# A change to a kernel

A Trainium2 kernel in raw Bass. Each change is traced through the code before it is run; then its result is given, and at the end why.

## The inputs

From the reference program:

~~~python
D_MODEL = 1024
BATCH = 1
SEQ = 128
DEPTH = 1
DEC_BATCH = 1
DEC_SEQ = 512
PAST_LEN = 128
GRID_W = 64
EPS = 1e-6
D_A = D_MODEL // 4
NH_A = 4
HD_A = D_A // NH_A
CHUNK = 128
D_B = D_MODEL // 2
HD_B = 64
NH_B = D_B // HD_B
NA_WIN_R = 8
NA_WIN_C = 16
ATTN_SCALE = HD_B ** -0.5
D_C = D_MODEL - D_A - D_B
SSM_CH = 16
SSM_G = D_C // SSM_CH
SSM_P = 64
DT_MIN = 0.001
DT_MAX = 0.1
D_IN = 2 * D_A + 3 * D_B + D_C
IN_SPLITS = (2 * D_A, 2 * D_A + D_B, 2 * D_A + 2 * D_B, 2 * D_A + 3 * D_B)
N_EXPERTS = 64
TOP_K = 8
N_EXP_GROUPS = 8
TOPK_GROUPS = 4
D_EXPERT = 256
D_SHARED = 256
ROUTE_SCALE = 2.5
MOE_BLOCK = 128
kernel_name = 'hybrid_prefix_diffusion_step'
~~~

The reference program's inputs, by name, type and shape:

~~~text
x_prompt: float32 [1, 128, 1024]
x_sample: float32 [1, 512, 1024]
cache_k: float32 [1, 1, 128, 8, 64]
cache_v: float32 [1, 1, 128, 8, 64]
state_ssm_re: float32 [1, 1, 2, 16, 64]
state_ssm_im: float32 [1, 1, 2, 16, 64]
c: float32 [1, 1024]
c_ctx: float32 [1024]
g_pre_mix: float32 [1, 1024]
g_post_mix: float32 [1, 1024]
g_pre_ffn: float32 [1, 1024]
g_post_ffn: float32 [1, 1024]
w_ada: float32 [1, 1024, 6144]
b_ada: float32 [1, 6144]
w_in: float32 [1, 1024, 2304]
w_out: float32 [1, 1024, 1024]
sgu_g: float32 [1, 256]
w_sp: float32 [1, 4, 128, 128]
b_sp: float32 [1, 4, 128]
rpb: float32 [1, 8, 15, 31]
ssm_a_re: float32 [1, 2, 16, 64]
ssm_a_im: float32 [1, 2, 16, 64]
ssm_log_dt: float32 [1, 2, 16]
ssm_b_re: float32 [1, 2, 16, 64, 16]
ssm_b_im: float32 [1, 2, 16, 64, 16]
ssm_c_re: float32 [1, 2, 16, 16, 64]
ssm_c_im: float32 [1, 2, 16, 16, 64]
ssm_d: float32 [1, 256]
w_glu: float32 [1, 256, 256]
b_glu: float32 [1, 256]
w_router: float32 [1, 1024, 64]
b_router: float32 [1, 64]
w_e_gate: float32 [1, 64, 1024, 256]
w_e_up: float32 [1, 64, 1024, 256]
w_e_down: float32 [1, 64, 256, 1024]
w_s_gate: float32 [1, 1024, 256]
w_s_up: float32 [1, 1024, 256]
w_s_down: float32 [1, 256, 1024]
~~~

## The kernel

This version passes the check below. Parts that the changes do not touch are left out, as marked.

~~~python
from contextlib import ExitStack
import numpy as np
import concourse.bass as bass
from concourse import mybir
F32 = mybir.dt.float32
BF16 = mybir.dt.bfloat16
I32 = mybir.dt.int32
ALU = mybir.AluOpType
ACT = mybir.ActivationFunctionType
AX = mybir.AxisListType
P = 128
D = 1024
KD = D // P
LAT, CTX = 512, 128
TOK = LAT + CTX
NT = TOK // P
# ... lines 17 to 30 left out
G, NS, CH = 16, 64, 16
GD = 2 * G
Q = 8
CL, CC = LAT // Q, CTX // Q
NC = CL + CC
SL = CL + 1 + CC + 1
NR = SL - 1
# ... lines 38 to 43 left out
MAXB = TOK // SB
# ... lines 45 to 63 left out
        self.sem, self.n = sem, 0
# ... lines 65 to 71 left out
def project(nc, k, a):
    bank, ring, hT, ident = k.bank, k.ring, k.hT, k.ident
    scope = ExitStack()
    sem = k.scoped_sem(scope)
    sb = k.scoped(scope)
# ... lines 77 to 80 left out
    pt = [sb(f"part{i}", [P, 512]) for i in range(2)]
# ... lines 82 to 105 left out
    Dg = sb("Dg", [CH, G, CH])
# ... lines 107 to 111 left out
    A, B = k.ring[3], k.mixed_flat[:, 0:GD * P]
# ... lines 113 to 143 left out
    def qk(what, js):
        return [(what, (j, part)) for j in js for part in range(2)]
# ... lines 146 to 152 left out
    at = {job: n for n, job in enumerate(jobs)}
# ... lines 154 to 156 left out
    before = {what: [w for w, z in loads if z == slot and use_of[w] == use_of[what] - 1] for what, slot in loads}
# ... lines 158 to 163 left out
    def _(sp):
        for v, c in enumerate((a["c_ctx"].rearrange("(p k) -> p k", k=KD), a["c"][0].rearrange("(p k) -> p k", k=KD))):
# ... lines 166 to 187 left out
        for i, prm in enumerate((a["ssm_a_re"], a["ssm_a_im"])):
# ... lines 189 to 193 left out
        for tile, pair in ((bre_im, (a["ssm_b_re"], a["ssm_b_im"])), (bim_re, (a["ssm_b_im"], a["ssm_b_re"]))):
            for h, prm in enumerate(pair):
                s5_load(tile[:, h * NS * CH:(h + 1) * NS * CH], prm[0].rearrange("d g p c -> (d g) (p c)"))
        for i, (top, low) in enumerate(((a["ssm_c_re"], a["ssm_c_im"]), (a["ssm_c_im"], a["ssm_c_re"]))):
            for h, prm in enumerate((top, low)):
# ... lines 199 to 235 left out
        sp.dma_start(k.rotD[0], A[:, 0:GD * SL]).then_inc(rot_out, 16)
        sp.dma_start(k.rotD[1], B[:, 0:GD * SL]).then_inc(rot_out, 16)
# ... lines 238 to 250 left out
    def _(pool):
# ... lines 252 to 280 left out
        def fetch(c):
            part = slice(512 * c, 512 * c + 512)
            pool.dma_start(brow[:, c % 2, :], a["b_ada"][0][part].partition_broadcast(2)).then_inc(row_in[c % 2], 16)
            if c // 2 in group_gain:
                half = slice((c % 2) * 512, (c % 2) * 512 + 512)
# ... lines 286 to 307 left out
    def _(act):
# ... lines 309 to 329 left out
        for n, (kind, i) in enumerate(jobs):
# ... lines 331 to 354 left out
            elif kind == "xT":
                t, h = i
                act.activation(hT[:, 4 * h:4 * h + 4, t * P:(t + 1) * P],
# ... lines 358 to 360 left out
            elif kind in "qk":
                j, part = i
                dst = k.qT if kind == "q" else k.kT
                tok = slice(0, LAT) if part == 0 else slice(LAT, TOK)
                dst, src = dst[:, j, tok], src[:, 0:(LAT, CTX)[part]]
                if kind == "q" and part == 0:
# ... lines 367 to 383 left out
            elif kind == "pc":
                act.activation(pct[i], src[:, 0:D_C], ACT.Copy).then_inc(acc_taken, 1)
                act.wait_ge(acc_taken, n + 1)
                act.dma_start(k.pcD[i * P:(i + 1) * P, :], pct[i]).then_inc(k.pc_sent, 16)
# ... lines 388 to 391 left out
    def _(dve):
# ... lines 393 to 405 left out
        for vec, tok in ((1, slice(0, LAT)), (0, slice(LAT, TOK))):
            for kk in range(KD):
                ts(hT[:, kk, tok], hT[:, kk, tok], modT[:, 1, kk, vec:vec + 1], modT[:, 0, kk, vec:vec + 1],
# ... lines 409 to 428 left out
        for part in (PI_HI, PI_MID, PI_LO):
            v(stt(ph[:, :], turns[:, :], -part, ph[:, :], ALU.mult, ALU.add))
        ts(ph[:, :], ph[:, :], 3.1415925, -3.1415925, ALU.min, ALU.max).then_inc(trig_arg, 1)
        dve.wait_ge(c_t, 1)
        for i, dst in enumerate((C1, C2)):
# ... lines 434 to 459 left out
        for src, xp, wp in ((pr, xpr, wpr), (pim, xpi, wpi)):
            cp(xp[:, :, G:GD], src[:, 0:Q, G:GD])
            cp(wp[:, :, 0:G], src[:, 1:Q + 1, 0:G])
            for s in range(Q):
                cp(xp[:, s, 0:G], src[:, Q - 1 - s, 0:G])
                last = cp(wp[:, s, G:GD], src[:, Q - s, G:GD])
# ... lines 466 to 489 left out
        def matrix(powers_r, powers_i, m1, m2, op):
            for d in range(2):
                g = slice(d * G, (d + 1) * G)
                w = slice(d * G * P, (d + 1) * G * P)
                va, vb = (z.rearrange("p (g s c) -> p s g c", g=G, c=CH) for z in (A[:, w], B[:, w]))
                shape = [P, Q, G, CH]
# ... lines 496 to 502 left out
        for g in range(G):
# ... lines 504 to 509 left out
        cp(kF[:, :, :], bank[5][:, 0:G * CH].rearrange("p (g c) -> p g c", c=CH))
        v(cp(kB[:, :, :], bank[6][:, 0:G * CH].rearrange("p (g c) -> p g c", c=CH)))
        v(tt(kB[0:CH], kB[0:CH], Dg[:, :, :], ALU.add))
        tt(kB[0:CH], kB[0:CH], bank[3][0:CH, 0:G * CH].rearrange("p (g c) -> p g c", c=CH), ALU.add).then_inc(K_taken, 1)
# ... lines 514 to 521 left out
        cosT, sinT = (z[:, 0:GD * SL].rearrange("p (g i) -> p g i", i=SL) for z in (A, B))
        spare = [z[:, GD * SL:GD * (SL + CL // 2)] for z in (A, B)]
        dve.memset(cosT[:, :, 0:1], 1.0)
        v(dve.memset(sinT[:, :, 0:1], 0.0))
        n = 1
        while n <= CL:
# ... lines 528 to 531 left out
            c_lo, s_lo, c_hi, s_hi = cosT[:, :, 0:m], sinT[:, :, 0:m], cosT[:, :, n:n + m], sinT[:, :, n:n + m]
# ... lines 533 to 541 left out
        cp(cosT[:, :, CL + 1:SL], cosT[:, :, 0:CC + 1])
        cp(sinT[:, :, CL + 1:SL], sinT[:, :, 0:CC + 1]).then_inc(rot_ready, 1)
        gate = slice(D_A, 2 * D_A)
# ... lines 545 to 585 left out
    def _(pe):
# ... lines 587 to 607 left out
        def turned_sum(c):
            pe.wait_ge(acc_taken, at[("ada", c)] + 1)
            g, lane = c // 2, slice(64 * (c % 2), 64 * (c % 2) + 64)
# ... lines 611 to 635 left out
        for t in range(NT):
            if t == 2:
# ... lines 638 to 648 left out
                for i, out in enumerate((bank[6], bank[4])):
# ... lines 650 to 653 left out
            for kk in range(KD):
                if t in (0, CTX_T):
                    pe.wait_ge(h_ready, kk + 1 + (KD if t else 0))
                last = pe.matmul(out[:, :], lhsT=hT[:, kk, t * P:(t + 1) * P], rhs=w[:, kk, :],
# ... lines 658 to 666 left out
        def s5_turned(part):
            if part == 0:
                pe.wait_ge(X_ready, 1)
            for n in (2 * part, 2 * part + 1):
# ... lines 671 to 676 left out
        def s5_kernels(g0):
            if g0 == 0:
                pe.wait_ge(XT_taken, GD // 4)
            for g in range(g0, g0 + G // 4):
                col = slice(g * CH, (g + 1) * CH)
                pe.matmul(bank[5][:, col], lhsT=A[:, g * P:(g + 1) * P], rhs=C1[:, g, :], start=True, stop=True)
                b = G + g
# ... lines 684 to 686 left out
            if g0 + G // 4 == G:
                last.then_inc(K_ready, 1)
        def columns(what, w, js, parts=range(2)):
            for j in js:
                for part in parts:
                    lo, n = ((0, LAT), (LAT, CTX))[part]
                    out = begin(what, (j, part))
                    for kk in range(KD):
                        last = pe.matmul(out[:, 0:n], lhsT=w[:, kk, j * P:(j + 1) * P], rhs=hT[:, kk, lo:lo + n],
                                         start=(kk == 0), stop=(kk == KD - 1))
                    end(last)
        def channels(w, t):
            out = begin("pc", t)
            for kk in range(KD):
                last = pe.matmul(out[:, 0:D_C], lhsT=hT[:, kk, t * P:(t + 1) * P], rhs=w[:, kk, 0:D_C],
# ... lines 702 to 717 left out
        s5_turned(1)
        columns("q", w, [3])
        mod(8)
        s5_turned(2)
        ada(9)
        s5_turned(3)
        w = weights("in", 2)
        columns("k", w, [0], [0])
        s5_kernels(0)
        s5_kernels(4)
        columns("k", w, [0], [1])
        s5_kernels(8)
        mod(9)
        ada(10)
        s5_kernels(12)
        columns("k", w, [1])
        mod(10)
        ada(11)
        columns("k", w, [2])
        mod(11)
        columns("k", w, [3])
        out = begin("kctx", 0)
        pe.wait_ge(acc_taken, at[("k", (3, 1))] + 1)
        for j in range(4):
            last = pe.transpose(out[:, j * P:(j + 1) * P], k.kT[:, j, LAT:TOK], ident[:, :])
        end(last)
        pe.wait_ge(ck_taken, 1)
        for h in range(NH_A):
            last = pe.transpose(bank[7][:, h * P:(h + 1) * P], k.wsp[:, h, :], ident[:, :])
        last.then_inc(wsp_t, 1)
        w = weights("in", 3)
        for t in range(NT):
            out = begin("v", t)
            for kk in range(KD):
                last = pe.matmul(out[:, :], lhsT=hT[:, kk, t * P:(t + 1) * P], rhs=w[:, kk, :],
                                 start=(kk == 0), stop=(kk == KD - 1))
            end(last)
        w = weights("in", 4)
        for t in range(NT):
            channels(w, t)
        pe.wait_ge(wsp_taken, 1)
        pe.wait_ge(vn_ready, 1)
        pe.wait_ge(K_taken, 1)
        for h in range(NH_A):
            pe.matmul(bank[3 + h][:, 0:NT * HD], lhsT=wspT[:, h, :], rhs=k.z[:, :, D_A + h * HD:D_A + (h + 1) * HD],
                      start=True, stop=True).then_inc(gate_ready, 1)
    scope.close()
    k.clear_sems()
def attend(nc, k, a):
    bank, psum, ident = k.bank, k.psum, k.ident
    scope = ExitStack()
    sem = k.scoped_sem(scope)
    sb = k.scoped(scope)
    NKEY = KEYS + P
    Vw = k.Vw
    cvs, ckT = k.cvs, k.ckT
    skew = k.skew
    bias = [sb(f"bias{i}", [P, 2, 3, KEYS]) for i in range(2)]
    prob = [sb(f"prob{i}", [P, 2, NKEY]) for i in range(2)]
    pT = [sb(f"pT{i}", [P, 2, NKEY]) for i in range(2)]
    nmax, psum_, pinv = (sb(n, [P, 2, 2]) for n in ("nmax", "psum_", "pinv"))
    v_in = k.v_in
    bias_ready, bias_used = sem("bias_ready"), sem("bias_used")
    ya_t, ya_taken = sem("ya_t"), sem("ya_taken")
    s_ready, max_ready, exp_ready, prob_ready = sem("s_ready"), sem("max_ready"), sem("exp_ready"), sem("prob_ready")
    t_ready, pT_ready, o_ready, o_taken = sem("t_ready"), sem("pT_ready"), sem("o_ready"), sem("o_taken")
    units = [(hp, None) for hp in range(NH // 2)] + [(hp, t) for hp in range(NH // 2) for t in range(4)]
    NU = len(units)
    lanes = [slice(0, HD), slice(HD, P)]
    block = scope.enter_context(nc.Block())
    def keys(u):
        return P if units[u][1] is None else NKEY
    def both(u):
        return psum[:, 2 * (u % 2):2 * (u % 2) + 2, 0:keys(u)]
    def query_columns(z, t):
        return z.rearrange("p (r c) -> p r c", c=GW)[:, :, QC * t:QC * (t + 1)]
    @block.sync
    def _(sp):
        for m in range(3):
            sp.dma_start(k.ring[MAT_RING[m]][:, :], k.matD[m]).then_inc(k.mats_in, 16)
# ... lines 798 to 803 stand in the diff
    @block.gpsimd
    def _(pool):
        for hp in range(NH // 2):
            if hp >= 2:
                pool.wait_ge(bias_used, 4 * (hp - 1))
            for x in range(2):
                rows = skew[:, 2 * hp + x, :].rearrange("p (r j) -> p r j", j=BW)
                for kind, off in enumerate((SHIFT, SHIFT - QC // 2, SHIFT - QC)):
                    ins = pool.tensor_tensor(bias[hp % 2][:, x, kind, :].rearrange("p (r j) -> p r j", j=KC),
                                             rows[:, :, off:off + KC],
                                             k.maskA[:, kind, :].unsqueeze(1).to_broadcast([P, GR, KC]), ALU.add)
            ins.then_inc(bias_ready, 1)
    @block.scalar
    def _(act):
        def exps(u):
            act.wait_ge(max_ready, u + 1)
            if u >= 2:
                act.wait_ge(t_ready, u - 1)
            for x in range(2):
                last = act.activation(prob[u % 2][:, x, 0:keys(u)], both(u)[:, x, :], ACT.Exp, bias=nmax[:, u % 2, x:x + 1],
                                      accum_out=psum_[:, u % 2, x:x + 1])
            last.then_inc(exp_ready, 1)
        def transposed(u):
            act.wait_ge(t_ready, u + 1)
            if u >= 2:
                act.wait_ge(o_ready, u - 1)
            act.activation(pT[u % 2][:, :, 0:keys(u)], psum[:, 4:6, 0:keys(u)], ACT.Copy).then_inc(pT_ready, 1)
        def out(u):
            hp, t = units[u]
            act.wait_ge(o_ready, u + 1)
            dst = k.mixedT[:, 2 + hp, :]
            dst = dst[:, LAT:TOK] if t is None else query_columns(dst[:, 0:LAT], t)
            src = bank[6 + u % 2][:, 0:P]
            act.activation(dst, src if t is None else src.rearrange("p (r c) -> p r c", c=QC), ACT.Copy).then_inc(o_taken, 1)
        def gated(n):
            act.wait_ge(ya_t, n + 1)
            if n < 2:
                act.activation(k.mixedT[:, n, 0:LAT], bank[n], ACT.Copy).then_inc(ya_taken, 1)
            else:
                act.activation(k.mixedT[:, 0:2, LAT:TOK], bank[0][:, 0:2 * P].rearrange("p (c n) -> p c n", c=2),
                               ACT.Copy).then_inc(ya_taken, 1)
        exps(0)
        for u in range(NU):
            if u + 1 < NU:
                exps(u + 1)
            if u == NU - 1:
                gated(0)
                gated(1)
            if u >= 2:
                out(u - 2)
            transposed(u)
        out(NU - 2)
        gated(2)
        out(NU - 1)
    @block.vector
    def _(dve):
        v = k.dve_chain.on(dve)
        tt, cp = dve.tensor_tensor, dve.tensor_copy
        def top(u):
            hp, t = units[u]
            dve.wait_ge(s_ready, u + 1)
            s = both(u)
            if t is not None:
                dve.wait_ge(bias_ready, hp + 1)
                tt(s[:, :, 0:KEYS], s[:, :, 0:KEYS], bias[hp % 2][:, :, KIND[t], :], ALU.add).then_inc(bias_used, 1)
                dve.wait_ge(bias_used, 4 * hp + t + 1)
            dve.tensor_reduce(nmax[:, u % 2, :], s, axis=AX.X, op=ALU.max, negate=True).then_inc(max_ready, 1)
        def norm(u):
            dve.wait_ge(exp_ready, u + 1)
            v(dve.reciprocal(pinv[:, u % 2, :], psum_[:, u % 2, :]))
            p = prob[u % 2][:, :, 0:keys(u)]
            tt(p, p, pinv[:, u % 2, :].unsqueeze(2).to_broadcast([P, 2, keys(u)]), ALU.mult).then_inc(prob_ready, 1)
        top(0)
        top(1)
        for u in range(NU):
            norm(u)
            if u + 2 < NU:
                top(u + 2)
    @block.tensor
    def _(pe):
        def scores(u):
            hp, t = units[u]
            if u >= 2:
                pe.wait_ge(exp_ready, u - 1)
            s = both(u)
            spans = [(0, P)] if t is None else [(0, KEYS), (KEYS, NKEY)]
            for n, (lo, hi) in enumerate(spans):
                for x, lane in enumerate(lanes):
                    q, kk = k.qT[lane, hp, :], k.kT[lane, hp, :]
                    if t is None:
                        q, kk = q[:, LAT:TOK], kk[:, LAT:TOK]
                    else:
                        q = q[:, t * P:(t + 1) * P]
                        kk = ckT[lane, hp, :] if n else \
                            kk[:, 0:LAT].rearrange("p (r c) -> p r c", c=GW)[:, :, KC0[t]:KC0[t] + KC]
                    last = pe.matmul(s[:, x, lo:hi], lhsT=q, rhs=kk, start=True, stop=True)
            last.then_inc(s_ready, 1)
        def turn(u):
            pe.wait_ge(prob_ready, u + 1)
            if u >= 1:
                pe.wait_ge(pT_ready, u)
            for x in range(2):
                for n in range(keys(u) // P):
                    last = pe.transpose(bank[4 + x][:, n * P:(n + 1) * P], prob[u % 2][:, x, n * P:(n + 1) * P], ident[:, :])
            last.then_inc(t_ready, 1)
        def values(u):
            hp, t = units[u]
            pe.wait_ge(pT_ready, u + 1)
            if u >= 2:
                pe.wait_ge(o_taken, u - 1)
            if t == 0 and hp == 0:
                pe.wait_ge(v_in, 16 * 16)
            vals = [k.vctx] if t is None else [Vw[:, t, 0, :], Vw[:, t, 1, :], cvs]
            for n, val in enumerate(vals):
                for x, lane in enumerate(lanes):
                    last = pe.matmul(bank[6 + u % 2][lane, 0:P], lhsT=val[:, (2 * hp + x) * HD:(2 * hp + x + 1) * HD],
                                     rhs=pT[u % 2][:, x, n * P:(n + 1) * P], start=(n == 0), stop=(n == len(vals) - 1))
            last.then_inc(o_ready, 1)
        def gated(n):
            if n < 2:
                for t in range(4):
                    last = pe.transpose(bank[n][:, t * P:(t + 1) * P], k.z[:, t, n * P:(n + 1) * P], ident[:, :])
            else:
                for c in range(2):
                    last = pe.transpose(bank[0][:, c * P:(c + 1) * P], k.z[:, CTX_T, c * P:(c + 1) * P], ident[:, :])
            last.then_inc(ya_t, 1)
        scores(0)
        scores(1)
        for u in range(NU):
            if u + 2 < NU:
                scores(u + 2)
            if u == NU - 1:
                gated(0)
                gated(1)
            turn(u)
            if u >= 1:
                values(u - 1)
        pe.wait_ge(ya_taken, 1)
        gated(2)
        values(NU - 1)
    scope.close()
    k.clear_sems()
def scan(nc, k, a):
    bank, ident, ring = k.bank, k.ident, k.ring
    scope = ExitStack()
    sem = k.scoped_sem(scope)
# ... lines 950 to 956 stand in the diff
    yb = sb("yb", [P, G * P])
    y2 = sb("y2", [P, Q, D_C])
    yT, sg = k.hT[:, 0:2, :], k.hT[:, 2, :]
    wg = sb("wg", [P, 2, D_C])
    bg = sb("bg", [P, 2])
    fin = sb("fin", [G, 2, P])
    st = sb("st", [G, 2, 2, NS])
    mats_in, near_in = k.mats_in, k.near_in
    rot_in, glu_in = sem("rot_in"), sem("glu_in")
    u_zero, u_t, u_taken = sem("u_zero"), sem("u_t"), sem("u_taken")
    V_ready, V_taken, vin_ready, H_ready, cs_ready = sem("V_ready"), sem("V_taken"), sem("vin_ready"), sem("H_ready"), sem("cs_ready2")
    Y_ready, Y_taken = sem("Y_ready"), sem("Y_taken")
    fin_t, st_ready, st_out = sem("fin_t"), sem("st_ready"), sem("st_out")
    yT_t, yT_taken, z_ready, sg_ready, sg_used = sem("yT_t"), sem("yT_taken"), sem("z_ready"), sem("sg_ready"), sem("sg_used")
    block = scope.enter_context(nc.Block())
    DIRS = (1, 0)
    NM = 8
    def groups(m):
        d, n = DIRS[m // 4], m % 4
# ... lines 976 to 983 stand in the diff
        sp.dma_start(ring[0][:, :].rearrange("p (k n) -> p k n", k=KD), w_out[:, :, 0:512]).then_inc(k.wout_in[0], 16)
        sp.wait_ge(V_ready, NM)
        sp.dma_start(ring[3][:, :].rearrange("p (k n) -> p k n", k=KD), w_out[:, :, 512:1024]).then_inc(k.wout_in[1], 16)
        for n, d in enumerate(DIRS):
            sp.wait_ge(st_ready, n + 1)
            for part, dst in enumerate((k.outs["new_re"], k.outs["new_im"])):
                sp.dma_start(dst[0, 0, d], st[:, d, part, :]).then_inc(st_out, 16)
        sp.wait_ge(st_out, 64)
    @block.gpsimd
    def _(pool):
        for z in (Uf, Ub):
            pool.memset(z[:, :, 0:1], 0.0)
            last = pool.memset(z[:, :, CL + 1:CL + 2], 0.0)
        last.then_inc(u_zero, 1)
    GB = 6
    halves = [(z, g0, min(GB, G - g0)) for z in (1, 0) for g0 in range(0, G, GB)]
    @block.scalar
    def _(act):
        act.wait_ge(u_zero, 1)
        for n, (z, g0, m) in enumerate(halves):
            act.wait_ge(u_t, n + 1)
            src = bank[6 + n % 2][:, 0:m * NC].rearrange("p (g c) -> p g c", c=NC)
            dst = (Uf, Ub)[z]
            act.activation(dst[:, g0:g0 + m, 1:CL + 1], src[:, :, 0:CL], ACT.Copy)
            act.activation(dst[:, g0:g0 + m, CL + 2:SL], src[:, :, CL:NC], ACT.Copy).then_inc(u_taken, 1)
        def turned_back(n):
            act.wait_ge(yT_t, n + 1)
            h, t4 = n // 2, 4 * (n % 2)
            src = bank[n % 2][:, 0:4 * NR].rearrange("p (t r) -> p t r", r=NR)
            dst = yT[:, h, :].rearrange("p (r t) -> p t r", t=Q)[:, t4:t4 + 4, :]
            act.activation(dst[:, :, 0:CL], src[:, :, 0:CL], ACT.Copy)
            act.activation(dst[:, :, CL:NC], src[:, :, CL + 1:NR], ACT.Copy).then_inc(yT_taken, 1)
        for m in range(NM):
            n = m % 4
            act.wait_ge(Y_ready, m + 1)
            if m < 4:
                act.activation(yb[0:NR, n * 512:(n + 1) * 512], bank[4 + m % 2][0:NR, :], ACT.Copy).then_inc(Y_taken, 1)
            else:
                act.activation(y2[0:NR, :, n * 4 * CH:(n + 1) * 4 * CH].rearrange("p t (g c) -> p g t c", g=4),
                               bank[4 + m % 2][0:NR, :].rearrange("p (g t c) -> p g t c", g=4, c=CH),
                               ACT.Gelu_apprx_tanh).then_inc(Y_taken, 1)
            if m == 6:
                turned_back(0)
                turned_back(1)
        turned_back(2)
        turned_back(3)
        act.wait_ge(glu_in, 32)
        for o in range(2):
            act.wait_ge(z_ready, o + 1)
            if o:
                act.wait_ge(sg_used, 1)
            act.activation(sg[:, 0:LAT], bank[2 + 4 * o][:, :], ACT.Sigmoid, bias=bg[:, o:o + 1])
            act.activation(sg[:, LAT:TOK], bank[3 + 4 * o][:, 0:CTX], ACT.Sigmoid, bias=bg[:, o:o + 1]).then_inc(sg_ready, 1)
    @block.vector
    def _(dve):
        v = k.dve_chain.on(dve)
        tt, cp = dve.tensor_tensor, dve.tensor_copy
        dve.memset(decay[:, :, 0:1], 0.0)
# ... lines 1042 to 1048 stand in the diff
            v(cp(fin[:, :, :], bank[6][0:G, 0:2 * P].rearrange("p (x n) -> p x n", x=2)))
            tt(st[:, d, 0, :], fin[:, 0, 0:NS], fin[:, 1, NS:P], ALU.subtract)
            tt(st[:, d, 1, :], fin[:, 0, NS:P], fin[:, 1, 0:NS], ALU.add).then_inc(st_ready, 1)
        for m in range(NM):
            i, n, gd, b = m // 4, m % 4, groups(m), 2 * (m % 2)
# ... lines 1054 to 1059 stand in the diff
            tt(out[0:NS], out[0:NS], other[0:NS], ALU.add)
            tt(out[NS:P], out[NS:P], other[NS:P], ALU.subtract).then_inc(vin_ready, 1)
            dve.wait_ge(vin_ready, 2 * m + 1)
            cp(out[:, :, 0], k.h0[:, gd]).then_inc(vin_ready, 1)
            dve.wait_ge(vin_ready, 2 * m + 2)
            dve.tensor_tensor_scan(h[:, :, :].rearrange("p g i -> p (g i)"),
                                   decay[:, gd, :].rearrange("p g i -> p (g i)"),
                                   out[:, :, :].rearrange("p g i -> p (g i)"), 0.0, ALU.mult, ALU.add).then_inc(H_ready, 1)
            dve.wait_ge(H_ready, m + 1)
            tt(cH[i][:, 4 * n:4 * n + 4, :], h[:, :, :], cosT[:, gd, :], ALU.mult)
            tt(sH[i][:, 4 * n:4 * n + 4, :], h[:, :, :], sinT[:, gd, :], ALU.mult).then_inc(cs_ready, 1)
            if m == 5:
                end_states(0)
        end_states(1)
        for o in range(2):
            dve.wait_ge(sg_ready, o + 1)
            tt(k.mixedT[:, 6 + o, :], yT[:, o, :], sg[:, :], ALU.mult).then_inc(sg_used, 1)
    @block.tensor
    def _(pe):
        def channels(n):
            z, g0, m = halves[n]
            if n >= 2:
                pe.wait_ge(u_taken, n - 1)
            for g in range(m):
                chan = k.pc[0:NC, g0 + g, :, :].rearrange("p s c -> p (s c)")
                out = bank[6 + n % 2][:, g * NC:(g + 1) * NC]
                if z == 0:
                    last = pe.transpose(out, chan, ident[0:NC, 0:NC])
                else:
                    last = pe.matmul(out, lhsT=chan, rhs=k.flip80[0:NC, :], start=True, stop=True)
            last.then_inc(u_t, 1)
        def inputs(m):
            i, n = m // 4, m % 4
            d, b = DIRS[i], 2 * (m % 2)
            src = (Uf, Ub)[d]
            pe.wait_ge(u_taken, 3 * i + (4 * n + 3) // GB + 1)
            if m >= 2:
                pe.wait_ge(V_taken, m - 1)
            for g in range(4):
                gd, u = d * G + 4 * n + g, src[:, 4 * n + g, :]
                col = slice(g * SL, (g + 1) * SL)
                pe.matmul(bank[b][:, col], lhsT=XT[:, gd * P:(gd + 1) * P], rhs=u, start=True, stop=True)
                pe.matmul(bank[b + 1][0:NS, col], lhsT=XT[:, gd * P + NS:(gd + 1) * P], rhs=u, start=True, stop=True)
                last = pe.matmul(bank[b + 1][NS:P, col], lhsT=XT[:, gd * P:gd * P + NS], rhs=u, start=True, stop=True)
            last.then_inc(V_ready, 1)
        def outputs(m):
            i, n = m // 4, m % 4
            d, out = DIRS[i], bank[4 + m % 2]
            if m >= 2:
                pe.wait_ge(Y_taken, m - 1)
            if i:
                pe.wait_ge(Y_taken, n + 1)
                pe.matmul(out[0:NR, :], lhsT=k.flip[0:NR, 0:NR], rhs=yb[0:NR, n * 512:(n + 1) * 512],
                          start=True, stop=False)
                for g in range(4):
                    gg = 4 * n + g
                    pe.matmul(out[0:NR, g * P:(g + 1) * P], lhsT=Uf[:, gg, 1:SL], rhs=near[:, gg, :], start=False, stop=False)
            pe.wait_ge(cs_ready, m + 1)
            for g in range(4):
                gg = 4 * n + g
                gd, o = d * G + gg, out[0:NR, g * P:(g + 1) * P]
                w = slice(gd * P, (gd + 1) * P)
                pe.matmul(o, lhsT=cH[i][:, gg, 0:NR], rhs=Wc[:, w], start=(i == 0), stop=False)
                last = pe.matmul(o, lhsT=sH[i][:, gg, 0:NR], rhs=Ws[:, w], start=False, stop=(i == 0 or g == 3))
            last.then_inc(Y_ready, 1)
        def end_states(i):
            if i:
                pe.wait_ge(st_ready, 1)
            for j, z in enumerate((cH[i], sH[i])):
                last = pe.transpose(bank[6][0:G, j * P:(j + 1) * P], z[:, :, SL - 1], ident[:, :])
            last.then_inc(fin_t, 1)
        def turn_back(n):
            h, t4 = n // 2, 4 * (n % 2)
            if n >= 2:
                pe.wait_ge(yT_taken, n - 1)
            for t in range(4):
                last = pe.transpose(bank[n % 2][:, t * NR:(t + 1) * NR], y2[0:NR, t4 + t, h * P:(h + 1) * P],
                                    ident[0:NR, 0:NR])
            last.then_inc(yT_t, 1)
        pe.wait_ge(k.pc_in, 16 * Q)
# ... lines 1140 to 1171 left out
        pe.wait_ge(glu_in, 32)
        for o in range(2):
            for i in range(2):
                pe.wait_ge(yT_taken, 2 * i + 2)
                for j, (lo, n) in enumerate(((0, LAT), (LAT, CTX))):
# ... lines 1177 to 1183 left out
def route(nc, k, a, scope, block):
    sem, bank, ident, ring, hT = k.sem, k.bank, k.ident, k.ring, k.hT
    sb = k.scoped(scope)
# ... lines 1187 to 1219 left out
    after, word = sb("after", [P, NE]), sb("word", [P, U])
# ... lines 1221 to 1226 left out
        sem(n) for n in ("mix_ready", "mix_sq", "mix_sum", "mix_rms", "x1_ready", "x1_sq", "x1_rms"))
# ... lines 1228 to 1230 left out
        sem(n) for n in ("score_ready", "iotas4", "selb_ready", "pos_ready", "word_ready", "table_t"))
    sort_ready, sorted_ready, fresh_ready = sem("sort_ready"), sem("sorted_ready"), sem("fresh_ready")
    gu_ready, silu_ready, hid_ready, hid_t, hidT_ready, dn_ready, dn_taken = (
        sem(n) for n in ("sgu_ready", "ssilu_ready", "shid_ready", "shid_t", "shidT_ready", "sdn_ready", "sdn_taken"))
# ... lines 1235 to 1311 left out
    def _(act):
        for t in range(NT):
# ... lines 1314 to 1324 left out
            for h in range(2):
                act.activation(hT[:, 4 * h:4 * h + 4, t * P:(t + 1) * P],
# ... lines 1327 to 1339 left out
    def _(dve):
# ... lines 1341 to 1344 left out
        for t in range(NT):
# ... lines 1346 to 1353 left out
            for h in range(2):
                half = slice(h * 512, (h + 1) * 512)
# ... lines 1356 to 1448 left out
        flat = lambda z: z[:, :, :].rearrange("p t e -> p (t e)")
        dve.wait_ge(fresh_ready, 1)
        v(dve.tensor_tensor_scan(flat(msel), flat(fresh), flat(sel), 0.0, ALU.mult, ALU.add))
        ts(k.wparts[:, :, :, 0], msel[:, :, :], -1.0, 2.0, ALU.add, ALU.mult)
        for part in range(1, 4):
            v(cp(k.wparts[:, :, :, part], wts[:, :, :]))
            if part < 3:
                v(tt(wts[:, :, :], wts[:, :, :], k.wparts[:, :, :, part], ALU.subtract))
        k.hidden = hidden
    @block.tensor
    def _(pe):
# ... lines 1460 to 1476 left out
        def logits(t):
# ... lines 1478 to 1480 left out
            for kk in range(KD):
                last = pe.matmul(bank[6][:, t * NE:(t + 1) * NE], lhsT=hT[:, kk, t * P:(t + 1) * P], rhs=wr[:, kk, :],
# ... lines 1483 to 1486 left out
        def up(t):
            if t >= 2:
                pe.wait_ge(hid_ready, t - 1)
            for kk in range(KD):
                last = pe.matmul(bank[2 + t % 2][:, :].rearrange("p (x f) -> p x f", x=2), lhsT=hT[:, kk, t * P:(t + 1) * P],
# ... lines 1492 to 1556 left out
def load_gu(sp, k, a, e, u):
    for h, w in enumerate((a["w_e_gate"][0], a["w_e_up"][0])):
# ... lines 1559 to 1571 left out
def experts(nc, k, a, scope, block):
    sem, bank, ident = k.sem, k.bank, k.ident
    sb = k.scoped(scope)
# ... lines 1575 to 1581 left out
    spare = k.hT[:, :, :].rearrange("p k n -> p (k n)")
# ... lines 1583 to 1589 left out
        sem(n) for n in ("hot_ready", "ids_ready", "found_ready", "toks_ready", "late_ready"))
# ... lines 1591 to 1593 left out
        sem(n) for n in ("gu_ready", "silu_ready", "hid_ready", "hid_t", "hidT_ready"))
# ... lines 1595 to 1597 left out
    def look(eng, field, it, u, top):
        at = slice(u * P + it, u * P + it + 1) if isinstance(it, int) else bass.ds(it + u * P, 1)
# ... lines 1600 to 1615 left out
    def _(sp):
# ... lines 1617 to 1639 left out
        for i, vec in enumerate((1, 0)):
# ... lines 1641 to 1647 left out
    def _(pool):
        def gather(it, u):
# ... lines 1650 to 1654 left out
            pool.indirect_dma_start(out=xg[u], out_offset=None, in_=k.h2D, bounds_check=2 * TOK - 1, oob_is_err=False,
# ... lines 1656 to 1660 left out
        def body(it, u, final=False):
# ... lines 1662 to 1666 left out
            pool.indirect_dma_start(out=k.yD, out_offset=bass.IndirectOffsetOnAxis(ap=dest[u][:, 0:1], axis=0),
                                    in_=yo[u], in_offset=None, bounds_check=2 * TOPK * TOK - 1,
# ... lines 1669 to 1684 left out
        def body(it, u, final=False):
# ... lines 1686 to 1738 left out
        def body(it, u, final=False):
# ... lines 1740 to 1784 left out
        def body(it, u, final=False):
# ... lines 1786 to 1817 left out
def combine(nc, k, a):
    scope = ExitStack()
    sb = k.scoped(scope)
# ... lines 1821 to 1836 left out
        k.sem(n) for n in ("summed", "right_ready", "left_ready", "sums_sq", "total_ready", "rms_ready", "scaled", "out_ready"))
# ... lines 1838 to 1843 left out
    def _(sp):
        for t in range(NT):
# ... lines 1846 to 1848 left out
            for j, (lo, hi) in enumerate(pieces[t]):
                cols = slice(lo * D, hi * D)
# ... lines 1851 to 1856 left out
    def _(pe):
        for t in range(NT):
# ... lines 1859 to 1864 left out
            for piece, (first, end) in enumerate(pieces[t]):
# ... lines 1866 to 1889 left out
            rows_of = stage[t % NS_].rearrange("p (j n) -> p n j", j=TOPK)
            groups = pieces[t] if t in (0, NT - 1) else [(0, TOPK)]
            n_in = 0
            for first, end in groups:
                while n_in < len(pieces[t]) and pieces[t][n_in][1] <= end:
                    dve.wait_ge(parts_in[t][n_in], 16)
                    n_in += 1
                ins = dve.tensor_reduce(sums[t % 2][:, :], rows_of[:, 0:DV, first:end], axis=AX.X, op=ALU.add)
                v(ins)
                ins = dve.tensor_tensor(acc, acc, sums[t % 2][:, :], ALU.add)
                if end < TOPK:
                    v(ins)
            ins.then_inc(left_ready, 1)
            dve.wait_ge(left_ready, t + 1)
            dve.tensor_tensor(gated[t % 2][:, 0:DV], acc, gate[t == CTX_T][:, 0:DV], ALU.mult).then_inc(summed, 1)
        def finish(t):
            dve.wait_ge(sums_sq, 2 * t + 2)
            dve.tensor_tensor(total[:, t:t + 1], ss[:, t, 0:1], ss[:, t, 1:2], ALU.add).then_inc(total_ready, 1)
            dve.tensor_tensor(gated[t % 2][:, DV:D], right(t), gate[t == CTX_T][:, DV:D], ALU.mult).then_inc(scaled, 1)
            dve.wait_ge(rms_ready, t + 1)
            v(dve.reciprocal(rstd[:, t:t + 1], rms[:, t:t + 1]))
            dve.wait_ge(scaled, t + 1)
            dve.scalar_tensor_tensor(k.accs[:, t, :], gated[t % 2][:, :], rstd[:, t:t + 1], k.x1[:, t, :],
                                     ALU.mult, ALU.add).then_inc(out_ready, 1)
        left(0)
        for t in range(NT):
            if t + 1 < NT - 1:
                left(t + 1)
            finish(t)
            if t + 1 == NT - 1:
                left(t + 1)
    scope.close()
NAMES = ["x_prompt", "x_sample", "cache_k", "cache_v", "state_ssm_re", "state_ssm_im", "c", "c_ctx",
         "g_pre_mix", "g_post_mix", "g_pre_ffn", "g_post_ffn", "w_ada", "b_ada", "w_in", "w_out",
         "sgu_g", "w_sp", "b_sp", "rpb", "ssm_a_re", "ssm_a_im", "ssm_log_dt", "ssm_b_re", "ssm_b_im",
         "ssm_c_re", "ssm_c_im", "ssm_d", "w_glu", "b_glu", "w_router", "b_router",
         "w_e_gate", "w_e_up", "w_e_down", "w_s_gate", "w_s_up", "w_s_down"]
OUTS = [("y_p", (1, CTX, D)), ("y_s", (1, LAT, D)), ("new_k", (1, 1, CTX, NH, HD)), ("new_v", (1, 1, CTX, NH, HD)),
        ("new_re", (1, 1, 2, G, NS)), ("new_im", (1, 1, 2, G, NS))]
def build(nc, ins, outs):
    ctx = ExitStack()
    with ctx:
        def sem(name):
            return ctx.enter_context(nc.semaphore(name))
        def scoped(stack):
            def sb(name, shape, dt=F32):
                return stack.enter_context(nc.sbuf_tensor(name, shape, dt))
            return sb
        def dram(name, shape):
            return nc.dram_tensor(name, shape, F32, kind="Internal").ap()
        k = Shared()
        k.outs = outs
        k.sem, k.scoped = sem, scoped
        local = []
        def scoped_sem(stack):
            def new(name):
                s = stack.enter_context(nc.semaphore(name))
                local.append(s.num)
                return s
            return new
        def clear_sems():
            nums = sorted(local)
            assert nums == list(range(nums[0], nums[-1] + 1))
            with nc.Block() as block:
                @block.sync
                def _(sp):
                    sp.sem_clear(range(nums[0], nums[-1] + 1))
            local.clear()
        k.scoped_sem, k.clear_sems = scoped_sem, clear_sems
        k.psum = ctx.enter_context(nc.psum_tensor("banks", [P, 8, 512], F32))
        k.bank = [k.psum[:, i, :] for i in range(8)]
        k.modD = dram("modD", [2, 6, D])
        k.vD = dram("vD", [LAT, D_B])
        k.pcD = dram("pcD", [TOK, D_C])
        k.lagD = dram("lagD", [CH, G, 2 * Q - 1, CH])
        k.matD = dram("matD", [3, P, GD * P])
        k.rotD = dram("rotD", [2, P, GD * SL])
        k.skewD = dram("skewD", [QC, NH, 15, BW])
        k.h2D = dram("h2D", [2 * TOK, 512])
        k.yD = dram("yD", [2 * TOPK * TOK, 512])
# ... lines 1970 to 1976 stand in the diff
        soft = ["rpb_in", "skew_out"] + [f"{n}{i}" for n in ("row_in", "mod_stored") for i in range(2)]
        k.soft = {name: sem(name) for name in soft}
        k.gate_in, k.out_sent = sem("gate_in"), sem("out_sent")
        sb = scoped(ctx)
# ... lines 1981 to 1987 stand in the diff
        k.mixedT = sb("mixedT", [P, KD, TOK])
        k.mixed_flat = k.mixedT[:, :, :].rearrange("p k n -> p (k n)")
        k.accs = k.mixed_flat.rearrange("p (t n) -> p t n", t=NT)
        early = ExitStack()
        sb = scoped(early)
        k.pc = sb("pc", [P, G, Q, CH])
        mid = ExitStack()
        sb = scoped(mid)
        k.z = sb("z", [P, NT, 2 * D_A])
        k.qT, k.kT = sb("qT", [P, 4, TOK]), sb("kT", [P, 4, TOK])
        k.vctx = sb("vctx", [P, D_B])
        k.cvs, k.ckT = sb("cvs", [P, D_B]), sb("ckT", [P, 4, P])
        k.sgu_b, k.wsp = sb("sgu_b", [P, D_A]), sb("wsp", [P, NH_A, P])
        k.maskA, k.skew = sb("maskA", [P, 3, KC]), sb("skew", [P, NH, GR * BW])
        a = ins
        project(nc, k, a)
        attend(nc, k, a)
        mid.close()
        scan(nc, k, a)
        early.close()
        sb = scoped(ctx)
        k.x1 = sb("x1", [P, NT, D])
        k.downs = sb("downs", [P, U, 2 * D])
        k.dn = [k.downs[:, i, :] for i in range(U)]
        k.gates = [sb(f"gates{i}", [P, D]) for i in range(2)]
        k.wparts, k.place = sb("wparts", [P, NT, NE, 4], BF16), sb("place", [P, NE, NT])
        k.table = sb("table", [1, 3, U * P], I32)
        k.longest = sb("longest_i", [1, 1], I32)
        k.slots, k.ids = sb("slots", [P, (MAXB + 1) * SB]), sb("ids", [P, NT, 5], BF16)
        k.half = sb("half", [P, 1])
        moe = ExitStack()
        block = moe.enter_context(nc.Block())
        route(nc, k, a, moe, block)
        experts(nc, k, a, moe, block)
        moe.close()
        combine(nc, k, a)
def kernel(**inputs):
    import concourse.bacc as bacc
    from concourse.bass_utils import run_bass_kernel_spmd
    nc = bacc.Bacc("TRN2", target_bir_lowering=False, num_devices=1)
    arrays = {n: np.ascontiguousarray(inputs[n]) for n in NAMES}
    ins = {n: nc.dram_tensor(n, x.shape, mybir.dt.from_np(x.dtype), kind="ExternalInput").ap() for n, x in arrays.items()}
    outs = {n: nc.dram_tensor(n, shape, F32, kind="ExternalOutput").ap() for n, shape in OUTS}
    build(nc, ins, outs)
    result = run_bass_kernel_spmd(nc, [arrays], core_ids=[0]).results[0]
    return tuple(result[n] for n, _ in OUTS)
~~~

## The check

Each version is built for the chip and then run in the instruction-level simulator with its race detector on. The run must end, and the outputs must be finite and agree with the reference within bounds. A version can fail by a data race, a semaphore race, a deadlock, NaN or inf, wrong values, a read of memory that it has not written, or a refusal by the build. The simulator fills memory that was never written with NaN and refuses most reads of bytes that still belong to an earlier tile.

## Change 1, to the kernel above

~~~diff
--- before.py
+++ after.py
@@ -798,6 +798,7 @@
         for s in range(Q):
             sp.dma_start(k.near[s * CH:(s + 1) * CH, :, :].rearrange("p g (t c) -> p g t c", c=CH),
                          k.lagD[:, :, Q - 1 - s:2 * Q - 1 - s, :]).then_inc(k.near_in, 16)
+        sp.dma_start(k.cosT, k.rotD[0].rearrange("p (g i) -> p g i", i=SL)).then_inc(k.cos_in, 16)
         sp.wait_ge(k.pc_sent, 16 * NT)
         for s in range(Q):
             sp.dma_start(k.pc[0:NC, :, s, :], k.pcD.rearrange("(i s) (g c) -> s i g c", s=Q, c=CH)[s]).then_inc(k.pc_in, 16)
@@ -950,7 +951,7 @@
     sb = k.scoped(scope)
     XT, Wc, Ws = (ring[i][:, :] for i in MAT_RING)
     near = k.near
-    cosT, sinT, decay = sb("cosT", [P, GD, SL]), sb("sinT", [P, GD, SL]), sb("decay", [P, GD, SL])
+    cosT, sinT, decay = k.cosT, sb("sinT", [P, GD, SL]), sb("decay", [P, GD, SL])
     Uf, Ub = sb("Uf", [P, G, SL]), sb("Ub", [P, G, SL])
     vin, turned, H = ([sb(f"{n}{i}", [P, 4, SL]) for i in range(2)] for n in ("vin", "turned", "H"))
     cH, sH = ([sb(f"{n}{i}", [P, G, SL]) for i in range(2)] for n in ("cH", "sH"))
@@ -976,8 +977,8 @@
         return slice(d * G + 4 * n, d * G + 4 * n + 4)
     @block.sync
     def _(sp):
-        sp.dma_start(cosT[:, :, :], k.rotD[0].rearrange("p (g i) -> p g i", i=SL)).then_inc(rot_in, 16)
-        sp.dma_start(sinT[:, :, :], k.rotD[1].rearrange("p (g i) -> p g i", i=SL)).then_inc(rot_in, 16)
+        for g in (slice(G, G + 4), slice(G + 4, GD), slice(0, G)):
+            sp.dma_start(sinT[:, g, :], k.rotD[1].rearrange("p (g i) -> p g i", i=SL)[:, g, :]).then_inc(rot_in, 16)
         sp.dma_start(wg[:, :, :], a["w_glu"][0].rearrange("(i p) n -> p i n", p=P)).then_inc(glu_in, 16)
         sp.dma_start(bg[:, :], a["b_glu"][0].rearrange("(o p) -> p o", p=P), allow_slow_non_contiguous=True).then_inc(glu_in, 16)
         w_out = a["w_out"][0].rearrange("(k p) n -> p k n", p=P)
@@ -1042,7 +1043,8 @@
         v(dve.memset(decay[:, :, CL + 1:CL + 2], 0.0))
         for lo, n in ((1, CL), (CL + 2, CC)):
             cp(decay[:, :, lo:lo + n], k.decay8[:, :].unsqueeze(2).to_broadcast([P, GD, n]))
-        dve.wait_ge(rot_in, 32)
+        dve.wait_ge(k.cos_in, 16)
+        dve.wait_ge(rot_in, 16)
         def end_states(i):
             d = DIRS[i]
             dve.wait_ge(fin_t, i + 1)
@@ -1054,6 +1056,8 @@
             dve.wait_ge(V_ready, m + 1)
             V, W = (bank[b + j][:, 0:4 * SL].rearrange("p (g i) -> p g i", i=SL) for j in range(2))
             out, other, h = vin[m % 2], turned[m % 2], H[m % 2]
+            if m in (1, 4):
+                dve.wait_ge(rot_in, 16 * (2 if m == 1 else 3))
             tt(out[:, :, :], V, cosT[:, gd, :], ALU.mult)
             tt(other[:, :, :], W, sinT[:, gd, :], ALU.mult).then_inc(V_taken, 1)
             dve.wait_ge(V_taken, m + 1)
@@ -1970,7 +1974,7 @@
         k.pool_chain, k.act_chain, k.dve_chain = (Chain(sem(n)) for n in ("pool_chain", "act_chain", "dve_chain"))
         k.consts = sem("consts")
         k.mats_in, k.near_in, k.skew_in, k.v_in = sem("mats_in"), sem("near_in"), sem("skew_in"), sem("v_in")
-        k.pc_in, k.pc_sent = sem("pc_in"), sem("pc_sent")
+        k.pc_in, k.pc_sent, k.cos_in = sem("pc_in"), sem("pc_sent"), sem("cos_in")
         k.wout_in = [sem(f"wout_in{i}") for i in range(2)]
         k.gu_in = [sem(f"gu_in{i}") for i in range(U)]
         k.dn_in = [sem(f"dn_in{i}") for i in range(U)]
@@ -1981,7 +1985,9 @@
         k.ident, k.flip, k.flip80, k.eps = sb("ident", [P, P]), sb("flip", [P, NR]), sb("flip80", [P, NC]), sb("eps", [P, 1])
         k.h0, k.decay8 = sb("h0", [P, GD]), sb("decay8", [P, GD])
         k.hT = sb("hT", [P, KD, TOK])
-        k.near = k.hT[:, :, :].rearrange("p k n -> p (k n)")[:, 3 * TOK:3 * TOK + G * P].rearrange("p (g n) -> p g n", g=G)
+        flat = k.hT[:, :, :].rearrange("p k n -> p (k n)")
+        k.cosT = flat[:, 0:GD * SL].rearrange("p (g i) -> p g i", i=SL)
+        k.near = flat[:, GD * SL:GD * SL + G * P].rearrange("p (g n) -> p g n", g=G)
         k.rings = sb("rings", [P, U, 2 * KD * F])
         k.ring = [k.rings[:, i, :] for i in range(U)]
         k.Vw = k.ring[0].rearrange("p (t h d) -> p t h d", t=4, h=2)
~~~

### Trace

1. The diff, hunk by hunk.
 - attend, SP: one added DMA from `k.rotD[0]` to `k.cosT`, incrementing `k.cos_in` by 16.
 - scan allocation: `cosT` becomes `k.cosT`; `sinT` and `decay` stay.
 - scan, SP: two `rot_in` DMAs (cos, sin) become three for `sinT`: groups G..G+4, G+4..GD and 0..G, each adding 16.
 - scan, DVE prologue: `wait_ge(rot_in, 32)` becomes `cos_in >= 16` and `rot_in >= 16`.
 - scan, DVE loop: at m=1 a wait for 32, at m=4 a wait for 48.
 - build: semaphore `cos_in` is added.
 - build: `k.cosT` is an alias of `hT`, and `k.near` moves inside `hT`.

2. Sizes of the alias. CL=64 and CC=16, so NC=80, SL=82, NR=81 and GD=32. cosT takes flat columns 0 to 2624. near takes 2624 to 2624+2048=4672. hT has 8*640=5120 columns. Both fit and they are disjoint. The DMA has destination [128, 32, 82] float32 and source [128, 32, 82] float32, which is legal on SP. A 4-byte start alignment holds. One SBUF tensor of 2624 columns per partition is dropped from scan, so space shrinks.

3. Is hT free when the attend DMA writes it? The readers of hT in project are the PE matmuls `columns`, `channels` and the v projection, and they lie before `scope.close()` and the clearing block. The older near DMAs already write hT in the same attend block, and the printed engine bodies of attend never touch hT. The new columns 0 to 1920 and 3968 to 4672 have the same last readers, as every `lhsT=hT[:, kk, ...]` runs over all kk. Closed by the end of project's block.

4. Has `rotD[0]` landed by then? It is written in project with `rot_out`. The wait lies in lines left out. Attend, fully printed, and the scan lines in the diff hold no wait on `rot_out`; scan's earlier read of the same DRAM therefore depended on a wait made in project. Moving the read from scan to attend stays behind that point. Nothing printed contradicts it.

5. cosT now overlaps `yT = k.hT[:, 0:2, :]` (columns 0 to 1280) and `sg = k.hT[:, 2, :]` (1280 to 1920). Can ACT overwrite cosT before DVE is done? DIRS is (1, 0), so m=0..3 reads groups 16..31, columns 1312 to 2624. m=4 reads 0 to 328, m=5 reads 328 to 656, m=6 reads 656 to 984, m=7 reads 984 to 1312.
 - `turned_back(0)` and `(1)` write h=0, columns 0 to 640, after ACT passed `Y_ready >= 7`. `outputs(6)` first waits `cs_ready >= 7`, incremented by the last DVE multiply of m=6. The Trainium skill states in its VectorE/ScalarE queue text that those queues are strict FIFO, so the reads of m=4 and m=5 lie before it; m=6 and m=7 start at column 656, beyond 640. 
 - `turned_back(2)` and `(3)` write 640 to 1280 after `Y_ready >= 8`, hence after `cs_ready >= 8`, which follows both cosT multiplies of m=7.
 - `sg` writes at 1280 to 1920 follow `z_ready`, and the PE gate matmuls wait for `yT_taken >= 2` and 4, the latter after the same point. Groups 16 to 23 were read there at m=0 and m=1.
 The alias holds.

6. Does near collide with anything new? Its last use is in `outputs(7)` on PE. Columns 2624 to 4672 are hT rows 4 to 7, and scan writes only rows 0 to 2. No collision. route rewrites hT only after scan's block.

7. `cos_in`: one DMA, total 16, one waiter at 16. It is a semaphore of the outer level, never among the `local` numbers, so the clear after attend leaves it alone. The local numbers shift by one together and stay contiguous.

8. `rot_in`, first trip. SP issues the three DMAs back to back in one Python loop:
 `sp.dma_start(sinT[:, g, :], ...).then_inc(rot_in, 16)`.
 No SP wait lies between them. Do the slices match the trips? m=0 reads groups 16..19 (first DMA), m=1..3 read 20..31 (second), m=4..7 read 0..15 (third). The waits 16, 32 and 48 match the issue order, and the total is 48, so nothing hangs.

9. But what does 16 prove? Each DMA spreads over 16 engines (128 partitions on the outer dimension), and each engine posts +1 when its own share lands. The Trainium skill, in the DMA page's section on why a semaphore rises by 16, says that when several DMAs in flight share one semaphore, a wait for an intermediate multiple can pass before the earlier DMA has landed, as the later one's early completions fill the count. The same page says completion is not FIFO per issuing engine. Example: 14 increments from the first DMA and 2 from the second give 16, and `dve.wait_ge(rot_in, 16)` passes while two engines' shares of sinT groups 16..19, eight partitions each, are missing.

10. Does something else hold DVE back for m=0? `V_ready >= 1` comes from PE, which waits on the matrices and `u_taken`, none of which is ordered with the sinT DMAs. `cos_in` belongs to another transfer. So the multiply `tt(other, W, sinT[:, gd, :])` at m=0 relies on the 16 alone. At m=1 the wait for 32 has the same gap, with the third DMA in flight (1312 columns against 984 for the second). Only the 48 at m=4 is the full total and is sound.

11. Does the former code have the same looseness? It waited for 32 of 32, a full total. The visible shared counters `glu_in` (32), `st_out` (64), `pc_in` (16*Q) and `v_in` (16*16) are all waited at their totals, while ordered pieces such as `wout_in[0]` and `wout_in[1]` have a semaphore each. The change introduces the partial wait.

12. Weighing. The aliasing of cosT with yT is sound through `cs_ready` and `Y_ready`; sizes, deadlock and space are clean. The fault is the partial waits on `rot_in`: increments of different DMAs in flight can meet them. The first is in scan at the DVE prologue. It is by nature a semaphore race; the data race on sinT is its consequence. The forecast is a semaphore race report on `rot_in`.

Verdict before the run: it fails with a semaphore race (chance of passing: 8 in 100).

### Result

The version failed with a semaphore race.

~~~text
SemaphoreRace: DVE (I-2613) waits for semaphore $195 rot_in >= 16, which can be met by SP (I-2526) (incremented it to 16) and also by SP (I-2528) (incremented it to 48): on hardware the wait may pass after either.
~~~

## Trying a fix

Step 9 found this fault: `rot_in >= 16` on DVE (I-2613) can be met through SP's I-2526 or through I-2528, the third `sinT` DMA. Step 10's wait for 32 has the same gap. Each of the three pieces needs its own semaphore.

~~~diff
--- before.py
+++ after.py
@@ -964,5 +964,5 @@
     st = sb("st", [G, 2, 2, NS])
     mats_in, near_in = k.mats_in, k.near_in
-    rot_in, glu_in = sem("rot_in"), sem("glu_in")
+    rot_in, glu_in = [sem(f"rot_in{i}") for i in range(3)], sem("glu_in")
     u_zero, u_t, u_taken = sem("u_zero"), sem("u_t"), sem("u_taken")
     V_ready, V_taken, vin_ready, H_ready, cs_ready = sem("V_ready"), sem("V_taken"), sem("vin_ready"), sem("H_ready"), sem("cs_ready2")
@@ -978,6 +978,6 @@
     @block.sync
     def _(sp):
-        for g in (slice(G, G + 4), slice(G + 4, GD), slice(0, G)):
-            sp.dma_start(sinT[:, g, :], k.rotD[1].rearrange("p (g i) -> p g i", i=SL)[:, g, :]).then_inc(rot_in, 16)
+        for i, g in enumerate((slice(G, G + 4), slice(G + 4, GD), slice(0, G))):
+            sp.dma_start(sinT[:, g, :], k.rotD[1].rearrange("p (g i) -> p g i", i=SL)[:, g, :]).then_inc(rot_in[i], 16)
         sp.dma_start(wg[:, :, :], a["w_glu"][0].rearrange("(i p) n -> p i n", p=P)).then_inc(glu_in, 16)
         sp.dma_start(bg[:, :], a["b_glu"][0].rearrange("(o p) -> p o", p=P), allow_slow_non_contiguous=True).then_inc(glu_in, 16)
@@ -1045,5 +1045,5 @@
             cp(decay[:, :, lo:lo + n], k.decay8[:, :].unsqueeze(2).to_broadcast([P, GD, n]))
         dve.wait_ge(k.cos_in, 16)
-        dve.wait_ge(rot_in, 16)
+        dve.wait_ge(rot_in[0], 16)
         def end_states(i):
             d = DIRS[i]
@@ -1058,5 +1058,5 @@
             out, other, h = vin[m % 2], turned[m % 2], H[m % 2]
             if m in (1, 4):
-                dve.wait_ge(rot_in, 16 * (2 if m == 1 else 3))
+                dve.wait_ge(rot_in[1 if m == 1 else 2], 16)
             tt(out[:, :, :], V, cosT[:, gd, :], ALU.mult)
             tt(other[:, :, :], W, sinT[:, gd, :], ALU.mult).then_inc(V_taken, 1)
~~~

Each semaphore now gets one DMA's 16 increments and one wait for all 16, before m=0, m=1 and m=4, the first reads of its groups. Scan allocates two more semaphores; with `rot_in` at 195 and under twenty after it, 256 should suffice, and the local numbers should stay contiguous. The remaining risk is an ordering fault around the `cosT` alias or the left-out wait on `rotD` that the first report hid; the printed chains make that unlikely. Chance of passing: 88 in 100.

The patched version passed the check.

The run confirms that three semaphores clear the report and that the build takes the two more; the patched version was not run on a chip. The patch cures the fault. SP still issues the three pieces back to back, so no overlap and no part of the change is given up. The forecast's left-out wait on `rotD` is a guess, and no run tested the `hT` alias or the early read alone.

## Why change 1 failed

The deciding rule is in the Trainium skill's DMA page: the 16 engines finish independently, so when DMAs in flight share a semaphore, only the full total proves that a given piece has landed. Before the change, DVE waited for 32 of 32. A chip would be exposed too: the page reports stale partitions seen on trn2 from this pattern. This kernel on a chip is not run.

The trace in hindsight. The forecast of the trace was right. Step 9 decided it, with step 8 showing no SP wait between the issues and step 10 showing that nothing else holds DVE at m=0. Recounted: 4, 12 and 16 groups of 82 give 328, 984 and 1312 columns; `cosT` ends at 2624 and `near` at 4672 of 5120. Step 3's list of the readers of `hT` in project is too short: the printed loop with `lhsT=hT[:, kk, t * P:(t + 1) * P], rhs=w[:, kk, :]` that waits on `h_ready` reads it on PE as well, and DVE's `ts(hT[:, kk, tok], hT[:, kk, tok], ...)` reads it in place. They too lie before the end of project's block, so its conclusion is unchanged. Steps 3 and 4 rested on left-out lines of project, and step 11 counted `v_in` as waited at its total although its increments are not printed. The patched version keeps the early `rotD[0]` read and the `hT` alias and passes with both, in the simulator only. Its run showed no second fault; the gap at m=1, which step 10 named, is closed as well.

To carry over. When a change splits one DMA into pieces so that the consumer can start early, check each intermediate wait: if the pieces are in flight together on one semaphore, then of the waits on that semaphore only one that counts all of them proves that any given piece has landed.
